# A change to a kernel

A Trainium2 kernel in raw Bass for eight cores. Each change is traced through the code before it is run; then its result is given, and at the end why.

## The inputs

From the reference program:

~~~python
D_MODEL = 2048
BATCH = 1
SEQ = 16384
DEPTH = 1
DEC_BATCH = 16
DEC_SEQ = 64
D_A = D_MODEL // 2
D_B = D_MODEL - D_A
CONV_A_W = 3
CONV_B_W = 31
D_IN = 3 * D_A + 2 * D_B
D_FF = 5632
EPS = 1e-6
def setup_inputs(seed: int = 0) -> dict:
    key = jax.random.key(seed)
    ks = jax.random.split(key, 20)
    f32 = jnp.float32
    nrm = lambda k, shape, scale: jax.random.normal(k, shape, f32) * scale
    gain = lambda k, shape: 1.0 + 0.01 * jax.random.normal(k, shape, f32)
    return {
        "x_prompt": nrm(ks[0], (BATCH, SEQ, D_MODEL), 1.0),
        "x_sample": nrm(ks[1], (DEC_BATCH, DEC_SEQ, D_MODEL), 1.0),
        "state_conv_a": nrm(ks[2], (DEPTH, DEC_BATCH, CONV_A_W - 1, D_A), 1.0),
        "state_conv_b": nrm(ks[3], (DEPTH, DEC_BATCH, CONV_B_W - 1, D_B), 1.0),
        "ffn1_norm": gain(ks[4], (DEPTH, D_MODEL)),
        "ffn1_w_gate": nrm(ks[5], (DEPTH, D_MODEL, D_FF), D_MODEL ** -0.5),
        "ffn1_w_up": nrm(ks[6], (DEPTH, D_MODEL, D_FF), D_MODEL ** -0.5),
        "ffn1_w_down": nrm(ks[7], (DEPTH, D_FF, D_MODEL), D_FF ** -0.5),
        "mix_norm": gain(ks[8], (DEPTH, D_MODEL)),
        "w_in": nrm(ks[9], (DEPTH, D_MODEL, D_IN), D_MODEL ** -0.5),
        "conv_a_w": nrm(ks[10], (DEPTH, CONV_A_W, D_A), CONV_A_W ** -0.5),
        "conv_b_w": nrm(ks[11], (DEPTH, CONV_B_W, D_B), CONV_B_W ** -0.5),
        "conv_b_bias": nrm(ks[12], (DEPTH, D_B), 0.01),
        "conv_b_ln_g": gain(ks[13], (DEPTH, D_B)),
        "conv_b_ln_b": nrm(ks[14], (DEPTH, D_B), 0.01),
        "w_out": nrm(ks[15], (DEPTH, D_A + D_B, D_MODEL), (D_A + D_B) ** -0.5),
        "ffn2_norm": gain(ks[16], (DEPTH, D_MODEL)),
        "ffn2_w_gate": nrm(ks[17], (DEPTH, D_MODEL, D_FF), D_MODEL ** -0.5),
        "ffn2_w_up": nrm(ks[18], (DEPTH, D_MODEL, D_FF), D_MODEL ** -0.5),
        "ffn2_w_down": nrm(ks[19], (DEPTH, D_FF, D_MODEL), D_FF ** -0.5),
        "final_norm": gain(jax.random.fold_in(key, 99), (D_MODEL,)),
    }
~~~

## The kernel

This version passes the check below. Parts that the changes do not touch are left out, as marked.

~~~python
import contextlib
import numpy as np
import concourse.bass as bass
import concourse.mybir as mybir
from concourse.bass_utils import run_bass_kernel_spmd
F32 = mybir.dt.float32
BF16 = mybir.dt.bfloat16
AF = mybir.ActivationFunctionType
ALU = mybir.AluOpType
P = 128
NCORES = 8
NPASS = 3
HALO = 32
SMP = 64
SA = 2
SB = 30
WA = 3
WB = 31
EPS = 1e-6
# ... lines 20 to 26 stand in the diff
        self.step, self.n, self.value, self.handle = step, 0, {}, None
    def up(self, *key):
        self.n += self.step
        assert self.value.setdefault(key, self.n) == self.n, key
        return self.handle, self.step
    def at(self, *key):
        return self.handle, self.value.get(key, 1) if self.handle is None else self.value[key]
    def end(self):
        return self.handle, max(self.value.values(), default=1)
# ... lines 36 to 40 left out
def build_program(D, FF, G, T):
    KC = D // P
    FC = FF // P
    NG = FC // G
    DA = D // 2
    CA = DA // P
    NCW = WA + WB + 3
    HN = T // 2
# ... lines 49 to 51 left out
    xin = dt("xin", [NPASS, P, KC, T], F32, kind="ExternalInput").ap()
    wgu = [dt(f"wgu{f}", [FC, 2, P, KC * P], F32, kind="ExternalInput").ap() for f in (1, 2)]
    wdn = [dt(f"wdn{f}", [NG * KC, P, G * P], F32, kind="ExternalInput").ap() for f in (1, 2)]
# ... lines 55 to 60 left out
    y_d = dt("y", [NPASS, P, KC, T], F32, kind="ExternalOutput").ap()
# ... lines 62 to 64 left out
    ym_d = dt("ym", [NPASS, P, KC, T], BF16, kind="Internal").ap()
    EXB = 3 * SB + T
    EXA = 3 * SA + T
    es = contextlib.ExitStack()
    sb = lambda name, shape, d: es.enter_context(nc.sbuf_tensor(name, shape, d))
    x = sb("x", [P, KC, T], F32)
    h = sb("h", [P, KC, T], BF16)
    ym = sb("ymix", [P, KC, T], BF16)
    actb = sb("actb", [P, G, T], BF16)
    w1 = sb("w1", [P, NW1, KC * P], BF16)
    w2 = sb("w2", [P, NW2, G * P], BF16)
    rows = sb("rows", [P, CA + 3, EXB], F32)
    exa = sb("exa", [P, EXA], F32)
    tmp = sb("tmp", [P, 4, HN], F32)
    sqt = sb("sqt", [P, 2, HN], F32)
    acc = sb("acc", [P, T], F32)
    rstd = sb("rstd", [P, T], F32)
    yst = sb("yst", [P, 2, T], BF16)
    nw = sb("nws", [P, 4, KC], F32)
# ... lines 84 to 86 left out
    sta = sb("sta", [P, CA, SA], F32)
    sinb = sb("sinb", [P, CA, 2, SB], F32)
    sina = sb("sina", [P, CA, 2, SA], F32)
    osta = sb("osta", [P, CA, 3, SA], F32)
    bank = [es.enter_context(nc.psum_tensor(f"bank{i}", [P, 512], F32)) for i in range(NBANK)]
# ... lines 92 to 98 stand in the diff
    nw_in = Sig(16)
    x_first = [Sig(16) for _ in range(KC)]
    x_in = [Sig(16) for _ in range(KC)]
# ... lines 102 to 114 stand in the diff
    bank_of = {}
    w1_last, w2_last = {}, {}
    own2 = [HALO if p == 0 else 0 for p in range(NPASS)]
    half1 = [(0, HN), (HN, HN)]
    def half2(p):
        ln = (T - own2[p]) // 2
        return [(own2[p], ln), (own2[p] + ln, ln)]
    norms = []
    for p in range(NPASS):
        norms += [("n1", p), ("n2", p)]
    for p in range(NPASS):
        norms += [("n3", p), ("nf", p)]
    gain = {"n1": 0, "n2": 1, "n3": 2, "nf": 3}
    def cols(nid, n):
        return half1[n] if nid[0] in ("n1", "n2") else half2(nid[1])[n]
# ... lines 130 to 135 left out
    def sq_order(nid):
        if nid == ("n1", 0):
            return [(d, n) for n in range(2) for d in range(KC)]
        if nid[0] == "n1":
            return [(d, n) for d in range(KC) for n in range(2)]
        if nid[0] == "n3":
            return out_order()
        return tail_order(KC, NW2)
    def tail_order(count, tail):
        out = [(d, n) for d in range(count - tail) for n in range(2)]
# ... lines 146 to 157 stand in the diff
        if p < NPASS - 1:
            segs = [(0, T, "zero" if p == 0 else "carry")]
        else:
            segs = [(0, T - 2 * SMP, "carry"), (T - 2 * SMP, SMP, "in0"), (T - SMP, SMP, "in1")]
        out, eo = [], 0
        for s0, ln, kd in segs:
# ... lines 164 to 179 stand in the diff
        return 6 if j >= J_TAP else 0
    def taps_down(q, g):
        return 0 if g > 1 else 2 if q < NPASS - 1 else 1
    def norm_tile(q):
        t = 2 * sum(sum(taps_mixer(q, c, 0)) for c in range(CA))
        for j in range(FC):
# ... lines 186 to 188 left out
            if (j + 1) % G == 0:
                t += KC * taps_down(q, j // G)
    J_LN = [norm_tile(q) for q in range(NPASS)]
    assert max(J_LN) + 9 + CA - 1 < FC and all((j + 6) % G for j in J_LN)
    def prog_pe(e):
        user = [None] * NBANK
        count = {"group": 0, "w1": 0, "w2": 0}
        def take(key, freed_by, freed_at):
            i = count["group"] % NBANK
            count["group"] += 1
            if user[i]:
                e.wait_ge(*user[i][0].at(*user[i][1]))
# ... lines 201 to 211 stand in the diff
                e.wait_ge(*w1_in[i % NW1].at(i))
            return lambda k: w1[:, i % NW1, k * P:(k + 1) * P]
        def w2_tile(i, first):
            if first:
                e.wait_ge(*w2_in[i % NW2].at(i))
            return lambda k: w2[:, i % NW2, k * P:(k + 1) * P]
        def norm_sum(nid, n):
            n0, nl = cols(nid, n)
            ps = take(("ones", nid, n), act, ("sd", nid, n))
            e.wait_ge(*dve.at("acc", nid, KC - 1, n))
            e.matmul(ps[:, 0:nl], lhsT=ones[:], rhs=acc[:, n0:n0 + nl], start=True, stop=True).then_inc(*mm.up("ones", nid, n))
        def ln_sum(q, n):
            n0, nl = half1[n]
            for name, src in (("lsum", lsum), ("lsq", lsq)):
                ps = take((name, q, n), dve, ("lmean", q, n) if name == "lsum" else ("lvar", q, n))
                e.wait_ge(*dve.at(name, q, CA - 1))
                e.matmul(ps[:, 0:nl], lhsT=ones[:], rhs=src[:, n0:n0 + nl], start=True, stop=True).then_inc(*mm.up(name, q, n))
        def ffn(p, f, q, nid_end):
            halves = half1 if f == 0 else half2(p)
# ... lines 231 to 239 stand in the diff
                        lhs = w1_tile(i, n == 0)
# ... lines 241 to 247 stand in the diff
                        if s == 0 and j == 0:
                            if nid == ("n1", 0):
                                norm_sum(nid, n)
                            elif f == 1 and n == 0:
                                norm_sum(nid, 1)
                    if q is not None and n == 1 and j == J_LN[q] + 5:
                        ln_sum(q, 0)
                        ln_sum(q, 1)
                v0 = count["w2"]
                for i, (d, n) in enumerate(down_order(g)):
                    n0, nl = halves[n]
                    ps = take(("down", p, f, g, d, n), dve, ("down", p, f, g, d, n))
                    lhs = w2_tile(v0 + d, n == 0)
# ... lines 261 to 267 stand in the diff
        def mixer(p):
            w0 = count["w1"]
            for c in range(CA):
                for n, (n0, nl) in enumerate(half1):
                    by_g, by_C = ((dve, "gr"), (dve, "cr")) if c == 0 else ((act, "sig"), (act, "cc"))
                    for s, (name, (by, at)) in enumerate((("u", (dve, "glu")), ("g", by_g), ("C", by_C),
                                                          ("v", (dve, "cv")), ("b", (dve, "ya")))):
                        i = w0 + 5 * c + s
                        ps = take((name, p, c, n), by, (at, p, c, n))
                        lhs = w1_tile(i, n == 0)
                        step = None
                        if s == 0 and c == 0:
# ... lines 280 to 290 stand in the diff
        def outp(p):
            w0 = count["w1"]
            for i, (d, n) in enumerate(out_order()):
                n0, nl = half2(p)[n]
                ps = take(("out", p, d, n), dve, ("out", p, d, n))
                lhs = w1_tile(w0 + d, n == 0)
                step = (lambda k: ym_in[k // 4].at(p)) if d == 0 and n == 0 else None
                group(("out", p, d, n), ps, n0, nl, lhs, ym, KC, step)
                w1_last[w0 + d] = ("out", p, d, n)
                if i == 0 and p:
                    norm_sum(("nf", p - 1), 1)
                if i == 2 * (KC - TAIL_O) + TAIL_O + 1:
                    norm_sum(("n3", p), 0)
            count["w1"] += KC
        e.wait_ge(*dve.at("ones"))
        for p in range(NPASS):
            ffn(p, 0, p - 1 if p else None, ("n2", p))
            mixer(p)
        for p in range(NPASS):
            outp(p)
            ffn(p, 1, NPASS - 1 if p == 0 else None, ("nf", p))
        norm_sum(("nf", NPASS - 1), 1)
    def act_square(e, nid, d, n):
        n0, nl = cols(nid, n)
        if nid[0] == "n1":
            e.wait_ge(*(x_in if nid[1] or n else x_first)[d].at("n1", nid[1]))
        elif nid[0] == "n3":
            e.wait_ge(*dve.at("out", nid[1], d, n))
        else:
            e.wait_ge(*dve.at("down", nid[1], 0 if nid[0] == "n2" else 1, NG - 1, d, n))
        if d == 0:
            if norm_before(nid):
                e.wait_ge(*mm.at("ones", norm_before(nid), 1))
# ... lines 324 to 330 left out
    def act_raw(e, nid, d, n):
        n0, nl = cols(nid, n)
        p = nid[1]
        if nid == ("n1", 0):
            e.wait_ge(*nw_in.end())
        elif nid[0] == "n1":
            e.wait_ge(*mm.at("b", p - 1, CA - 1, n))
        elif nid[0] == "n2":
            e.wait_ge(*mm.at("up", p, 0, FC - 1, 1))
        else:
            e.wait_ge(*(mm.at("up", p - 1, 1, FC - 1, 1) if p else mm.at("b", NPASS - 1, CA - 1, 1)))
        e.activation(out=h[:, d, n0:n0 + nl], in_=x[:, d, n0:n0 + nl], func=AF.Identity,
                     scale=nw[:, gain[nid[0]], d:d + 1]).then_inc(*act.up("raw", nid, d, n))
    def act_root(e, nid, n):
        n0, nl = cols(nid, n)
        prev = norm_before(nid)
        if prev:
            e.wait_ge(*dve.at("y" if prev[0] == "nf" else "h", prev, KC - 1, 1))
        e.wait_ge(*mm.at("ones", nid, n))
        e.activation(out=rstd[:, n0:n0 + nl], in_=bank[bank_of[("ones", nid, n)]][:, 0:nl], func=AF.Ln,
                     scale=1.0 / D, bias=EPS).then_inc(*act.up("sd", nid, n))
        e.wait_ge(*act.at("sd", nid, n))
# ... lines 353 to 372 stand in the diff
                    e.wait_ge(*mm.at("gate", p, f, j, n))
                    e.wait_ge(*dve.at("act", p, f, *before[k - 4]))
                    src = bank[bank_of[("gate", p, f, j, n)]][:, 0:nl]
                before.append((j, n))
                e.activation(out=tmp[:, k % 4, 0:nl], in_=src, func=AF.Silu).then_inc(*act.up("silu", p, f, j, n))
                k += 1
                if q is not None:
                    act_ln(e, q, j, n)
            if g == NG - 1:
                for i, (d, n) in enumerate(down_order(g)):
# ... lines 383 to 389 stand in the diff
        if 0 <= c < CA:
            e.wait_ge(*all_taps(q))
            if c >= 3:
# ... lines 393 to 395 left out
        if j == J_LN[q] + 7:
# ... lines 397 to 402 left out
            e.activation(out=lsq[:, n0:n0 + nl], in_=lt0[:, n0:n0 + nl], func=AF.Exp,
                         scale=-0.5).then_inc(*act.up("lrs", q, n))
        c = j - (J_LN[q] + 9)
        if 0 <= c < CA and n == 1:
            e.wait_ge(*dve.at("lcv", q, c))
            e.wait_ge(*(ym_out[c % 2].at(q, c - 2, 1) if c >= 2 else ym_out[c % 2].at(q, CA - 2 + c, 0)))
            e.activation(out=yst[:, c % 2, :], in_=cvo[c], func=AF.Silu, scale=cw[:, c, WA + WB + 1:WA + WB + 2],
                         bias=cw[:, c, WA + WB + 2:WA + WB + 3]).then_inc(*act.up("yb", q, c))
    def act_mixer(e, p):
        act_root(e, ("n2", p), 1)
        for c in range(CA):
            for n, (n0, nl) in enumerate(half1):
                last = c == CA - 1 and n == 1 and p + 1 < NPASS
                if last:
                    for d in range(KC // 2):
                        act_raw(e, ("n1", p + 1), d, 0)
                if c == 0:
                    e.wait_ge(*dve.at("gr", p, c, n))
                    src = tmp[:, n, 0:nl]
                else:
                    e.wait_ge(*mm.at("g", p, c, n))
                    e.wait_ge(*dve.at("glu", p, c - 1, n))
                    src = bank[bank_of[("g", p, c, n)]][:, 0:nl]
                e.activation(out=tmp[:, n, 0:nl], in_=src, func=AF.Sigmoid).then_inc(*act.up("sig", p, c, n))
                if last:
                    for d in range(KC // 2, KC):
                        act_raw(e, ("n1", p + 1), d, 0)
# ... lines 430 to 442 stand in the diff
            for d in range(KC):
                act_raw(e, ("n1", p + 1), d, 1)
    def next_chunks(c, n):
        d = (2 * (c - 5) + n) * KC // 4
        return range(d, d + KC // 4)
    def prog_act(e):
        for d in range(KC):
            act_square(e, ("n1", 0), d, 0)
            act_raw(e, ("n1", 0), d, 0)
        act_root(e, ("n1", 0), 0)
        for p in range(NPASS):
            act_ffn(e, p, 0, p - 1 if p else None, ("n2", p))
            act_mixer(e, p)
        for p in range(NPASS):
            for i, (d, n) in enumerate(out_order()):
                act_square(e, ("n3", p), d, n)
                act_raw(e, ("n3", p), d, n)
                if i == 2 * (KC - TAIL_O) + TAIL_O + 1:
# ... lines 461 to 467 stand in the diff
        if d > 0:
            k = sq_no(nid, d, n)
            if d > 1:
                e.wait_ge(*dve.at("acc", nid, d - 1, n))
            e.tensor_tensor(out=acc[:, n0:n0 + nl], in0=acc[:, n0:n0 + nl], in1=sqt[:, k % 2, 0:nl],
                            op=ALU.add).then_inc(*dve.up("acc", nid, d, n))
            dve.value[("sqadd", k)] = dve.value[("acc", nid, d, n)]
# ... lines 475 to 481 stand in the diff
                                   op0=ALU.mult, op1=ALU.mult).then_inc(*dve.up("h", nid, d, n))
    def dve_times(e, what, out, in0, in1):
        e.tensor_tensor(out=out, in0=in0, in1=in1, op=ALU.mult).then_inc(*dve.up(*what))
        e.wait_ge(*dve.at(*what))
    def dve_down(e, p, f, g, d, n):
        n0, nl = (half1 if f == 0 else half2(p))[n]
        xs = x[:, d, n0:n0 + nl]
        e.wait_ge(*mm.at("down", p, f, g, d, n))
        if g > 0:
            e.wait_ge(*dve.at("down", p, f, g - 1, d, n))
        e.scalar_tensor_tensor(out=xs, in0=bank[bank_of[("down", p, f, g, d, n)]][:, 0:nl], scalar=0.5, in1=xs,
                               op0=ALU.mult, op1=ALU.add).then_inc(*dve.up("down", p, f, g, d, n))
    def taps(e, q, done, count):
        last = q == NPASS - 1
        for t in range(done["taps"], min(done["taps"] + count, TAPS)):
            done["taps"] += 1
            c, k = divmod(t, WB)
            if last:
                ln, e1 = T - 2 * SMP, SB + T - 2 * SMP
                parts = [(rows[:, c, k:k + ln], cvo[c][:, 0:ln]),
                         (rows[:, c, e1:e1 + 2 * (SB + SMP)].rearrange("p (s w) -> p s w", w=SB + SMP)[:, :, k:k + SMP],
                          cvo[c][:, ln:T].rearrange("p (s w) -> p s w", w=SMP))]
            else:
                parts = [(rows[:, c, k:k + T], cvo[c])]
            for i, (src, dst) in enumerate(parts):
                if k == 0:
                    e.wait_ge(*dve.at("past", q, c))
                    e.wait_ge(*dve.at("glu", q, c, 1))
                    if i == 0 and c > 0:
                        e.wait_ge(*dve.at("tap", q, c - 1, WB - 1, len(parts) - 1))
                        if last:
                            e.wait_ge(*ob_out[c - 1].end())
                        else:
                            e.wait_ge(*dve.at("keep", q, c - 1))
                    e.tensor_scalar(out=dst, in0=src, scalar1=cw[:, c, WA:WA + 1], scalar2=cw[:, c, WA + WB:WA + WB + 1],
                                    op0=ALU.mult, op1=ALU.add).then_inc(*dve.up("tap", q, c, k, i))
# ... lines 518 to 523 left out
    def dve_ln(e, q, done, j, n):
        taps(e, q, done, taps_tile(q, j) // 2)
        if j == J_LN[q]:
            if n == 0 and q == NPASS - 1:
                e.wait_ge(*ob_out[CA - 1].end())
# ... lines 529 to 540 left out
        if j == J_LN[q] + 6:
            n0, nl = half1[n]
            e.wait_ge(*mm.at("lsum", q, n))
            e.wait_ge(*mm.at("lsum", q, 1))
            e.tensor_scalar(out=lsum[:, n0:n0 + nl], in0=bank[bank_of[("lsum", q, n)]][:, 0:nl], scalar1=1.0 / DA,
                            scalar2=None, op0=ALU.mult).then_inc(*dve.up("lmean", q, n))
            e.wait_ge(*dve.at("lmean", q, n))
            e.tensor_tensor(out=lt0[:, n0:n0 + nl], in0=lsum[:, n0:n0 + nl], in1=lsum[:, n0:n0 + nl],
                            op=ALU.mult).then_inc(*dve.up("lmsq", q, n))
            e.wait_ge(*dve.at("lmsq", q, n))
            e.wait_ge(*mm.at("lsq", q, n))
            e.scalar_tensor_tensor(out=lt1[:, n0:n0 + nl], in0=bank[bank_of[("lsq", q, n)]][:, 0:nl], scalar=1.0 / DA,
                                   in1=lt0[:, n0:n0 + nl], op0=ALU.mult, op1=ALU.subtract).then_inc(*dve.up("lvar", q, n))
        c = j - (J_LN[q] + 9)
        if 0 <= c < CA and n == 0:
            e.wait_ge(*act.at("lrs", q, 1))
            e.tensor_tensor(out=cvo[c], in0=cvo[c], in1=lsum, op=ALU.subtract).then_inc(*dve.up("lc", q, c))
            e.wait_ge(*dve.at("lc", q, c))
            e.tensor_tensor(out=cvo[c], in0=cvo[c], in1=lsq, op=ALU.mult).then_inc(*dve.up("lcv", q, c))
    def dve_ffn(e, p, f, q, done, nid_end):
        halves = half1 if f == 0 else half2(p)
# ... lines 562 to 578 stand in the diff
                    if k >= 4:
                        e.wait_ge(*dve.at("act", p, f, *before[k - 4]))
                    elif f == 0 and p > 0 or f == 1 and p == 0:
                        e.wait_ge(*dve.at("ya", p - 1 if f == 0 else NPASS - 1, CA - 1, 1))
                    elif f == 1:
                        e.wait_ge(*dve.at("act", p - 1, 1, FC - 1, 1))
# ... lines 585 to 591 stand in the diff
                                in1=bank[bank_of[("up", p, f, j, n)]][:, 0:nl], op=ALU.mult).then_inc(*dve.up("act", p, f, j, n))
                before.append((j, n))
                k += 1
                if q is not None:
                    dve_ln(e, q, done, j, n)
            for i, (d, n) in enumerate(down_order(g)):
                dve_down(e, p, f, g, d, n)
                if g < NG - 1:
                    if q is not None and (taps_down(q, g) == 2 or n == 1):
                        taps(e, q, done, min(taps_down(q, g), 1))
                    continue
# ... lines 603 to 616 stand in the diff
    def dve_mixer(e, p, done):
        segb, sega = segments(p, SB), segments(p, SA)
        done["taps"] = 0
        for c in range(CA):
# ... lines 621 to 623 left out
            for i, (s0, ln, kd, eo) in enumerate(segb):
# ... lines 625 to 632 left out
            for i, (s0, ln, kd, eo) in enumerate(sega):
                dst = exa[:, eo:eo + SA]
                if kd == "zero":
                    t = e.memset(dst, 0.0)
                else:
                    t = e.tensor_copy(out=dst, in_=sta[:, c, :] if kd == "carry" else sina[:, c, int(kd[-1]), :])
# ... lines 639 to 645 stand in the diff
                    e.wait_ge(*act.at("rstd", ("n2", p), n))
                    e.wait_ge(*dve.at("act", p, 0, FC - 1, 1))
                    e.wait_ge(*mm.at("g", p, c, n))
                    e.tensor_tensor(out=t0, in0=bank[bank_of[("g", p, c, n)]][:, 0:nl], in1=r,
                                    op=ALU.mult).then_inc(*dve.up("gr", p, c, n))
                e.wait_ge(*act.at("sig", p, c, n))
                if c == 0:
                    dve_times(e, ("sr", p, n), t0, t0, r)
                pcs = pieces(n, segb)
                for i, (bo, ln, tc, sg) in enumerate(pcs):
                    ec = sg[3] + SB + (tc - sg[0])
                    t = e.tensor_tensor(out=rows[:, c, ec:ec + ln], in0=bank[bank_of[("u", p, c, n)]][:, bo:bo + ln],
                                        in1=tmp[:, n, bo:bo + ln], op=ALU.mult)
                t.then_inc(*dve.up("glu", p, c, n))
# ... lines 660 to 671 stand in the diff
                                        in1=tmp[:, 2 + n, bo:bo + ln], op=ALU.mult)
# ... lines 673 to 678 stand in the diff
                        o = tmp[:, 2 + n, bo:bo + ln]
                        if k == 0:
                            t = e.tensor_scalar(out=o, in0=exa[:, ec:ec + ln], scalar1=cw[:, c, 0:1], scalar2=None,
                                                op0=ALU.mult)
                        else:
                            t = e.scalar_tensor_tensor(out=o, in0=exa[:, ec:ec + ln], scalar=cw[:, c, k:k + 1], in1=o,
                                                       op0=ALU.mult, op1=ALU.add)
# ... lines 686 to 700 stand in the diff
                        for m in range(2):
                            dve_add(e, ("n1", p + 1), d, m)
            e.wait_ge(*dve.at("glu", p, c, 1))
            if p < NPASS - 1:
                e.tensor_copy(out=stb[:, c, :], in_=rows[:, c, T:T + SB])
                e.tensor_copy(out=sta[:, c, :], in_=exa[:, T:T + SA]).then_inc(*dve.up("keep", p, c))
            else:
                for i, (s0, ln, kd, eo) in enumerate(sega):
                    t = e.tensor_copy(out=osta[:, c, i, :], in_=exa[:, eo + ln:eo + ln + SA])
                t.then_inc(*dve.up("keep", p, c))
    def prog_dve(e):
        done = {"taps": 0}
        e.memset(ones[:], 1.0).then_inc(*dve.up("ones"))
        for d in range(KC):
            dve_add(e, ("n1", 0), d, 0)
        e.wait_ge(*nw_in.end())
        for p in range(NPASS):
            dve_ffn(e, p, 0, p - 1 if p else None, done, ("n2", p))
            if p == 0:
                e.wait_ge(*cst.end())
            dve_mixer(e, p, done)
        for p in range(NPASS):
            order = out_order()
            for i, (d, n) in enumerate(order):
                n0, nl = half2(p)[n]
                e.wait_ge(*mm.at("out", p, d, n))
                before = x[:, d, n0:n0 + nl]
                if p == 0 or d >= len(pre):
                    e.wait_ge(*x_in[d].at("x1", p))
                else:
                    before = pre[d][:, n0:n0 + nl]
                    e.wait_ge(*x_pre[d].at(p))
                    e.wait_ge(*y_first[d].at(p - 1))
                    if n == 1:
                        e.wait_ge(*x_out[d].at("y", p - 1))
                e.tensor_tensor(out=x[:, d, n0:n0 + nl], in0=bank[bank_of[("out", p, d, n)]][:, 0:nl],
                                in1=before, op=ALU.add).then_inc(*dve.up("out", p, d, n))
                if i >= 1:
                    dve_add(e, ("n3", p), *order[i - 1])
            dve_add(e, ("n3", p), *order[-1])
            dve_ffn(e, p, 1, NPASS - 1 if p == 0 else None, done, ("nf", p))
            dve_out(e, ("nf", p), 0, KC, 1)
    def prog_pool(e):
        count = {"w1": 0, "w2": 0}
        def load1(src):
            i = count["w1"]
            count["w1"] += 1
            if i >= NW1:
                e.wait_ge(*mm.at(*w1_last[i - NW1]))
            e.dma_start(out=w1[:, i % NW1, :], in_=src).then_inc(*w1_in[i % NW1].up(i))
        def load2(src):
            i = count["w2"]
            count["w2"] += 1
            if i >= NW2:
                e.wait_ge(*mm.at(*w2_last[i - NW2]))
            e.dma_start(out=w2[:, i % NW2, :], in_=src).then_inc(*w2_in[i % NW2].up(i))
        def ffn(f, loaded=0):
            for g in range(NG):
                for i in range(max(2 * g * G, loaded), 2 * (g + 1) * G):
                    load1(wgu[f][i // 2, i % 2])
                for d in range(KC):
                    load2(wdn[f][g * KC + d])
        for i in range(2):
# ... lines 764 to 777 stand in the diff
            e.dma_start(out=x[:, d, 0:HN], in_=xin[0, :, d, 0:HN]).then_inc(*x_first[d].up("n1", 0))
        for d in range(KC):
            e.dma_start(out=x[:, d, HN:T], in_=xin[0, :, d, HN:T]).then_inc(*x_in[d].up("n1", 0))
        e.dma_start(out=cw[:].rearrange("p c k -> p (c k)"), in_=cw_d).then_inc(*cst.up(1))
        e.dma_start(out=sinb[:].rearrange("p c s k -> p (c s k)"), in_=sb_d).then_inc(*cst.up(2))
        e.dma_start(out=sina[:].rearrange("p c s k -> p (c s k)"), in_=sa_d).then_inc(*cst.up(3))
        for p in range(NPASS):
            if p:
                store_yb(e, p - 1)
            for d in range(KC):
                e.wait_ge(*dve.at("down", p, 0, NG - 1, d, 1))
                e.dma_start(out=x1_d[p, :, d, :], in_=x[:, d, :]).then_inc(*x_out[d].up("x1", p))
            for c in range(CA):
                if 1 <= c <= 4:
                    for d in range(4 * c - 4, 4 * c):
                        e.wait_ge(*dve.at("h", ("n2", p), d, 1))
                        e.wait_ge(*x_out[d].at("x1", p))
                        if p + 1 < NPASS:
                            e.dma_start(out=x[:, d, :], in_=xin[p + 1, :, d, :]).then_inc(*x_in[d].up("n1", p + 1))
                        else:
                            e.dma_start(out=x[:, d, :], in_=x1_d[0, :, d, :]).then_inc(*x_in[d].up("x1", 0))
                if p == NPASS - 1 and c == 4:
                    load_ym(e, 0)
                if p == NPASS - 1:
                    e.wait_ge(*dve.at("glu", p, c, 1))
                    for i, (s0, ln, kd, eo) in enumerate(segments(p, SB)):
# ... lines 804 to 810 stand in the diff
        for p in range(NPASS):
            if p == 0:
                store_yb(e, NPASS - 1)
            if p + 1 < NPASS:
                load_ym(e, p + 1)
            if p + 1 < NPASS:
                for d in range(len(pre)):
                    if p == 0:
                        e.wait_ge(*act.at("yb", NPASS - 1, CA - 1))
                        e.wait_ge(*dve.at("lcv", NPASS - 1, CA - 1))
                    else:
                        e.wait_ge(*dve.at("out", p, d, 1))
# ... lines 823 to 829 stand in the diff
                for d in range(len(pre), KC):
                    e.wait_ge(*y_first[d].at(p))
                    e.wait_ge(*x_out[d].at("y", p))
                    e.dma_start(out=x[:, d, :], in_=x1_d[p + 1, :, d, :]).then_inc(*x_in[d].up("x1", p + 1))
# ... lines 834 to 853 stand in the diff
        s.n, s.handle = 0, es.enter_context(nc.semaphore(name))
    with es:
        with nc.Block() as block:
            @block.tensor
            def _(e):
                prog_pe(e)
            @block.scalar
            def _(e):
                prog_act(e)
            @block.vector
            def _(e):
                prog_dve(e)
            @block.gpsimd
            def _(e):
                prog_pool(e)
            @block.sync
            def _(e):
                prog_sp(e)
    return nc
def prep_inputs(inp, G):
    f = lambda a: np.ascontiguousarray(np.asarray(a, dtype=np.float32))
    xp = f(inp["x_prompt"])[0]
    xs = f(inp["x_sample"])
    SEQ, D = xp.shape
    KC = D // P
    DA = D // 2
    CA = DA // P
    FC = inp["ffn1_w_gate"].shape[-1] // P
    NG = FC // G
    PT = SEQ // NCORES
    T = (HALO + PT + 2 * SMP) // NPASS
# ... lines 885 to 925 left out
    CA = DA // P
# ... lines 927 to 943 left out
def kernel(**inputs):
    D = inputs["x_prompt"].shape[-1]
    FF = inputs["ffn1_w_gate"].shape[-1]
    G = pick_group(FF // P)
# ... lines 948 to 951 left out
~~~

## The check

Each version is built for the chip and then run in the instruction-level simulator with its race detector on. The run must end, and the outputs must be finite and agree with the reference within bounds. A version can fail by a data race, a semaphore race, a deadlock, NaN or inf, wrong values, a read of memory that it has not written, or a refusal by the build. The simulator fills memory that was never written with NaN and refuses most reads of bytes that still belong to an earlier tile.

## Change 1, to the kernel above

~~~diff
--- before.py
+++ after.py
@@ -20,7 +20,6 @@
 NW1 = 6
 NW2 = 5
 NBANK = 8
-LEAD = 3
 TAIL_O = 4
 class Sig:
     def __init__(self, step=1):
@@ -92,7 +91,7 @@
     cvo = [rows[:, (c - 1) % (CA + 1), 0:T] for c in range(CA)]
     pre = [rows[:, d, 0:T] for d in range(CA + 3)] + [exa[:, 0:T]]
     lsum, lsq, lt0, lt1 = rows[:, CA - 1, 0:T], rows[:, CA + 1, 0:T], rows[:, CA + 2, 0:T], exa[:, 0:T]
-    mm, act, dve = Sig(), Sig(), Sig()
+    mm, act, dve, pool = Sig(), Sig(), Sig(), Sig()
     w1_in = [Sig(16) for _ in range(NW1)]
     w2_in = [Sig(16) for _ in range(NW2)]
     cst = Sig(16)
@@ -102,13 +101,14 @@
     x_pre = [Sig(16) for _ in range(CA + 4)]
     x_out = [Sig(16) for _ in range(KC)]
     y_first = [Sig(16) for _ in range(KC)]
+    y_last = [Sig(16) for _ in range(KC)]
     ym_in = [Sig(16) for _ in range(4)]
     ym_out = [Sig(16) for _ in range(2)]
     ob_out = [Sig(16) for _ in range(CA)]
     oa_out = Sig(16)
-    sigs = {"mm": mm, "act": act, "dve": dve, "cst": cst, "nw_in": nw_in, "oa_out": oa_out}
+    sigs = {"mm": mm, "act": act, "dve": dve, "pool": pool, "cst": cst, "nw_in": nw_in, "oa_out": oa_out}
     for name, many in (("w1_in", w1_in), ("w2_in", w2_in), ("x_first", x_first), ("x_in", x_in),
-                       ("x_pre", x_pre), ("x_out", x_out), ("y_first", y_first), ("ym_in", ym_in),
+                       ("x_pre", x_pre), ("x_out", x_out), ("y_first", y_first), ("y_last", y_last), ("ym_in", ym_in),
                        ("ym_out", ym_out), ("ob_out", ob_out)):
         for i, s in enumerate(many):
             sigs[f"{name}{i}"] = s
@@ -146,12 +146,17 @@
         return out + [(d, n) for n in range(2) for d in range(count - tail, count)]
     def lead_order(j0, count):
         return [(j, n) for n in range(2) for j in range(j0, j0 + count)]
-    def ffn_order(g):
+    def lead(nid):
+        return 2 if nid == ("n1", 0) else 3
+    def ffn_order(nid, g):
         if g == 0:
-            return lead_order(0, LEAD) + lead_order(LEAD, 2) + [(j, n) for j in range(LEAD + 2, G) for n in range(2)]
+            m = lead(nid)
+            return lead_order(0, m) + lead_order(m, 2) + [(j, n) for j in range(m + 2, G) for n in range(2)]
         return [(j, n) for j in range(g * G, (g + 1) * G) for n in range(2)]
     def out_order():
         return lead_order(0, NW1) + tail_order(KC, TAIL_O)[2 * NW1:]
+    def others(p, d):
+        return p == NPASS - 1 and d % 3 == 2
     def down_order(g):
         return tail_order(KC, NW2 if g == NG - 1 else 0)
     def segments(p, S):
@@ -164,16 +169,18 @@
             out.append((s0, ln, kd, eo))
             eo += S + ln
         return out
-    def pieces(n, segs):
+    def skip(p, n):
+        return HALO - SA if p == 0 and n == 0 else 0
+    def pieces(n, segs, off=0):
         n0, nl = half1[n]
         res = []
         for sg in segs:
-            a, b = max(n0, sg[0]), min(n0 + nl, sg[0] + sg[1])
+            a, b = max(n0 + off, sg[0]), min(n0 + nl, sg[0] + sg[1])
             if a < b:
                 res.append((a - n0, b - a, a, sg))
         return res
     TAPS = CA * WB
-    J_TAP = LEAD + 1
+    J_TAP = 4
     def taps_mixer(q, c, n):
         return {0: (0, 0), 1: (0, 0), 5: (2, 3), 6: (2, 3)}.get(c, (4, 4))
     def taps_tile(q, j):
@@ -201,11 +208,11 @@
             user[i] = (freed_by, freed_at)
             bank_of[key] = i
             return bank[i]
-        def group(key, ps, n0, nl, lhs, rhs, nk, stepwise=None):
+        def group(key, ps, n0, nl, lhs, rhs, nk, stepwise=None, off=0):
             for k in range(nk):
                 if stepwise is not None:
                     e.wait_ge(*stepwise(k))
-                t = e.matmul(ps[:, 0:nl], lhsT=lhs(k), rhs=rhs[:, k, n0:n0 + nl], start=(k == 0), stop=(k == nk - 1))
+                t = e.matmul(ps[:, off:nl], lhsT=lhs(k), rhs=rhs[:, k, n0 + off:n0 + nl], start=(k == 0), stop=(k == nk - 1))
             t.then_inc(*mm.up(*key))
         def w1_tile(i, first):
             if first:
@@ -231,9 +238,9 @@
             nid = ("n1", p) if f == 0 else ("n3", p)
             w0 = count["w1"]
             for g in range(NG):
-                for j, n in ffn_order(g):
+                for j, n in ffn_order(nid, g):
                     n0, nl = halves[n]
-                    raw = j < LEAD
+                    raw = j < lead(nid)
                     for s, name, freed in ((0, "gate", (dve, "gr") if raw else (act, "silu")), (1, "up", (dve, "act"))):
                         i = w0 + 2 * j + s
                         ps = take((name, p, f, j, n), freed[0], (freed[1], p, f, j, n))
@@ -241,7 +248,7 @@
                         step = None
                         if s == 0 and j == 0:
                             step = lambda k: act.at("raw", nid, k, n)
-                        elif s == 0 and j == LEAD:
+                        elif s == 0 and j == lead(nid):
                             step = lambda k: dve.at("h", nid, k, n)
                         group((name, p, f, j, n), ps, n0, nl, lhs, h, KC, step)
                         w1_last[i] = (name, p, f, j, n)
@@ -261,7 +268,7 @@
                     step = (lambda k: dve.at("act", p, f, g * G + k, n)) if d == 0 else None
                     group(("down", p, f, g, d, n), ps, n0, nl, lhs, actb, G, step)
                     w2_last[v0 + d] = ("down", p, f, g, d, n)
-                    if g == NG - 1 and i == 2 * (KC - NW2) + NW2 + 1:
+                    if g == NG - 1 and i == 2 * (KC - NW2) + NW2 + (nid_end[0] == "n2"):
                         norm_sum(nid_end, 0)
                 count["w2"] += KC
             count["w1"] += 2 * FC
@@ -280,11 +287,11 @@
                             step = lambda k: act.at("raw", ("n2", p), k, n)
                         elif s == 0 and c == 1:
                             step = lambda k: dve.at("h", ("n2", p), k, n)
-                        group((name, p, c, n), ps, n0, nl, lhs, h, KC, step)
+                        group((name, p, c, n), ps, n0, nl, lhs, h, KC, step, skip(p, n) if s > 1 else 0)
                         w1_last[i] = (name, p, c, n)
                         if c == 0 and s == 0 and n == 0:
                             norm_sum(("n2", p), 1)
-                        if c == CA - 1 and s == 2 and n == 0 and p + 1 < NPASS:
+                        if c == CA - 1 and s == 4 and n == 0 and p + 1 < NPASS:
                             norm_sum(("n1", p + 1), 0)
                             norm_sum(("n1", p + 1), 1)
             count["w1"] += NWIN
@@ -353,20 +360,21 @@
         e.activation(out=rstd[:, n0:n0 + nl], in_=rstd[:, n0:n0 + nl], func=AF.Exp,
                      scale=-0.5).then_inc(*act.up("rstd", nid, n))
     def head_chunks(j):
-        return range((0, 4, 10)[j], (4, 10, KC)[j])
+        return range((0, 6)[j], (6, KC)[j])
     def act_ffn(e, p, f, q, nid_end):
         halves = half1 if f == 0 else half2(p)
+        nid = ("n1", p) if f == 0 else ("n3", p)
         k, before = 0, []
         for g in range(NG):
-            for j, n in ffn_order(g):
+            for j, n in ffn_order(nid, g):
                 n0, nl = halves[n]
-                if p == 0 and f == 0 and j < LEAD and n == 0:
+                if p == 0 and f == 0 and j < lead(nid) and n == 0:
                     for d in head_chunks(j):
                         act_square(e, ("n1", 0), d, 1)
                         act_raw(e, ("n1", 0), d, 1)
                 elif p == 0 and f == 0 and j == 0 and n == 1:
                     act_root(e, ("n1", 0), 1)
-                if j < LEAD:
+                if j < lead(nid):
                     e.wait_ge(*dve.at("gr", p, f, j, n))
                     src = tmp[:, k % 4, 0:nl]
                 else:
@@ -383,7 +391,7 @@
                     act_square(e, nid_end, d, n)
                     if nid_end[0] == "n2":
                         act_raw(e, nid_end, d, n)
-                    if i == 2 * (KC - NW2) + NW2 + 1:
+                    if i == 2 * (KC - NW2) + NW2 + (nid_end[0] == "n2"):
                         act_root(e, nid_end, 0)
     def act_ln(e, q, j, n):
         c = 2 * (j - J_LN[q]) + n
@@ -430,13 +438,14 @@
                 if c > 0:
                     e.wait_ge(*mm.at("C", p, c, n))
                     e.wait_ge(*dve.at("ya", p, c - 1, n))
-                    e.activation(out=tmp[:, 2 + n, 0:nl], in_=bank[bank_of[("C", p, c, n)]][:, 0:nl],
+                    o = skip(p, n)
+                    e.activation(out=tmp[:, 2 + n, o:nl], in_=bank[bank_of[("C", p, c, n)]][:, o:nl],
                                  func=AF.Identity).then_inc(*act.up("cc", p, c, n))
                 if p + 1 < NPASS and c in (5, 6):
                     for d in next_chunks(c, n):
                         for m in range(2):
                             act_square(e, ("n1", p + 1), d, m)
-                if p + 1 < NPASS and c == CA - 1 and n == 0:
+                if last:
                     act_root(e, ("n1", p + 1), 0)
                     act_root(e, ("n1", p + 1), 1)
         if p + 1 < NPASS:
@@ -461,7 +470,22 @@
                     act_root(e, ("n3", p), 0)
             act_root(e, ("n3", p), 1)
             act_ffn(e, p, 1, NPASS - 1 if p == 0 else None, ("nf", p))
+            if p == NPASS - 1:
+                act_last(e, 0)
             act_root(e, ("nf", p), 1)
+        act_last(e, 1)
+        n0, nl = half2(NPASS - 1)[1]
+        for d in range(1, KC, 2):
+            e.wait_ge(*(act if others(NPASS - 1, d) else dve).at("y", ("nf", NPASS - 1), d, 1))
+            e.dma_start(out=y_d[NPASS - 1, :, d, n0:n0 + nl], in_=x[:, d, n0:n0 + nl]).then_inc(
+                *y_last[d].up(0))
+    def act_last(e, n):
+        n0, nl = half2(NPASS - 1)[n]
+        for d in range(KC):
+            if others(NPASS - 1, d):
+                e.wait_ge(*pool.at("yr", d, n))
+                e.activation(out=x[:, d, n0:n0 + nl], in_=x[:, d, n0:n0 + nl], func=AF.Identity,
+                             scale=nw[:, 3, d:d + 1]).then_inc(*act.up("y", ("nf", NPASS - 1), d, n))
     def dve_add(e, nid, d, n):
         n0, nl = cols(nid, n)
         e.wait_ge(*act.at("sq", nid, d, n))
@@ -475,7 +499,7 @@
     def dve_h(e, nid, n):
         n0, nl = cols(nid, n)
         e.wait_ge(*act.at("rstd", nid, n))
-        e.wait_ge(*(mm.at("b", nid[1], 0, n) if nid[0] == "n2" else mm.at("up", nid[1], 0 if nid[0] == "n1" else 1, LEAD - 1, n)))
+        e.wait_ge(*(mm.at("b", nid[1], 0, n) if nid[0] == "n2" else mm.at("up", nid[1], 0 if nid[0] == "n1" else 1, lead(nid) - 1, n)))
         for d in range(KC):
             g = nw[:, gain[nid[0]], d:d + 1]
             e.scalar_tensor_tensor(out=h[:, d, n0:n0 + nl], in0=x[:, d, n0:n0 + nl], scalar=g, in1=rstd[:, n0:n0 + nl],
@@ -562,17 +586,17 @@
         nid = ("n1", p) if f == 0 else ("n3", p)
         k, before = 0, []
         for g in range(NG):
-            for j, n in ffn_order(g):
+            for j, n in ffn_order(nid, g):
                 n0, nl = halves[n]
                 t = tmp[:, k % 4, 0:nl]
-                if p == 0 and f == 0 and j < LEAD and n == 0:
+                if p == 0 and f == 0 and j < lead(nid) and n == 0:
                     for d in head_chunks(j):
                         dve_add(e, nid, d, 1)
                 if j == 0 and n == 1:
                     dve_h(e, nid, 0)
-                elif j == LEAD and n == 0:
+                elif j == lead(nid) and n == 0:
                     dve_h(e, nid, 1)
-                if j < LEAD:
+                if j < lead(nid):
                     r = rstd[:, n0:n0 + nl]
                     e.wait_ge(*act.at("rstd", nid, n))
                     e.wait_ge(*mm.at("gate", p, f, j, n))
@@ -585,7 +609,7 @@
                     e.tensor_tensor(out=t, in0=bank[bank_of[("gate", p, f, j, n)]][:, 0:nl], in1=r,
                                     op=ALU.mult).then_inc(*dve.up("gr", p, f, j, n))
                 e.wait_ge(*act.at("silu", p, f, j, n))
-                if j < LEAD:
+                if j < lead(nid):
                     dve_times(e, ("sr", p, f, j, n), t, t, r)
                 e.wait_ge(*mm.at("up", p, f, j, n))
                 e.tensor_tensor(out=actb[:, j - g * G, n0:n0 + nl], in0=t,
@@ -603,14 +627,18 @@
                 if i >= 1:
                     dve_add(e, nid_end, *down_order(g)[i - 1])
                 r = i - (2 * (KC - NW2) + NW2)
-                if nid_end[0] == "nf" and r >= 2:
-                    dve_out(e, nid_end, 5 * (r - 2), 5 * (r - 1) if r < NW2 - 1 else KC, 0)
+                if nid_end[0] == "nf" and r in (2, 3):
+                    dve_out(e, nid_end, 2 * r - 4, 2 * r - 2, 0)
             if g == NG - 1:
                 dve_add(e, nid_end, *down_order(g)[-1])
+                if nid_end[0] == "nf":
+                    dve_out(e, nid_end, 4, KC, 0)
     def dve_out(e, nid, d0, d1, n):
         n0, nl = cols(nid, n)
         e.wait_ge(*act.at("rstd", nid, n))
         for d in range(d0, d1):
+            if others(nid[1], d):
+                continue
             e.wait_ge(*act.at("sq", nid, d, n))
             e.scalar_tensor_tensor(out=x[:, d, n0:n0 + nl], in0=x[:, d, n0:n0 + nl], scalar=nw[:, 3, d:d + 1],
                                    in1=rstd[:, n0:n0 + nl], op0=ALU.mult, op1=ALU.mult).then_inc(*dve.up("y", nid, d, n))
@@ -639,7 +667,9 @@
             t.then_inc(*dve.up("pasta", p, c))
             for n in range(2):
                 n0, nl = half1[n]
-                t0, t1, r = tmp[:, n, 0:nl], tmp[:, 2 + n, 0:nl], rstd[:, n0:n0 + nl]
+                off = skip(p, n)
+                t0, r = tmp[:, n, 0:nl], rstd[:, n0:n0 + nl]
+                t1, r1 = tmp[:, 2 + n, off:nl], rstd[:, n0 + off:n0 + nl]
                 if (c, n) in ((0, 1), (1, 0)):
                     dve_h(e, ("n2", p), c)
                 if c == 0:
@@ -660,12 +690,12 @@
                 taps(e, p, done, taps_mixer(p, c, n)[0])
                 if c == 0:
                     e.wait_ge(*mm.at("C", p, c, n))
-                    dve_times(e, ("cr", p, c, n), t1, bank[bank_of[("C", p, c, n)]][:, 0:nl], r)
-                    dve_times(e, ("cr2", p, n), t1, t1, r)
+                    dve_times(e, ("cr", p, c, n), t1, bank[bank_of[("C", p, c, n)]][:, off:nl], r1)
+                    dve_times(e, ("cr2", p, n), t1, t1, r1)
                 else:
                     e.wait_ge(*act.at("cc", p, c, n))
                 e.wait_ge(*mm.at("v", p, c, n))
-                pcs = pieces(n, sega)
+                pcs = pieces(n, sega, off)
                 for i, (bo, ln, tc, sg) in enumerate(pcs):
                     ec = sg[3] + SA + (tc - sg[0])
                     t = e.tensor_tensor(out=exa[:, ec:ec + ln], in0=bank[bank_of[("v", p, c, n)]][:, bo:bo + ln],
@@ -673,6 +703,9 @@
                 t.then_inc(*dve.up("cv", p, c, n))
                 e.wait_ge(*dve.at("pasta", p, c))
                 e.wait_ge(*dve.at("cv", p, c, n))
+                off += SA if off else 0
+                t1, r1 = tmp[:, 2 + n, off:nl], rstd[:, n0 + off:n0 + nl]
+                pcs = pieces(n, sega, off)
                 for k in range(WA):
                     for i, (bo, ln, tc, sg) in enumerate(pcs):
                         ec = sg[3] + k + (tc - sg[0])
@@ -686,15 +719,15 @@
                     t.then_inc(*dve.up("tapa", p, c, n, k))
                     e.wait_ge(*dve.at("tapa", p, c, n, k))
                 if c == 0:
-                    dve_times(e, ("tr", p, n), t1, t1, r)
+                    dve_times(e, ("tr", p, n), t1, t1, r1)
                 e.wait_ge(*mm.at("b", p, c, n))
                 if n == 0:
                     if c >= 2:
                         e.wait_ge(*ym_out[c % 2].at(p, c - 2, 0))
                     elif p > 0:
                         e.wait_ge(*ym_out[c % 2].at(p - 1, CA - 2 + c, 1))
-                e.tensor_tensor(out=yst[:, c % 2, n0:n0 + nl], in0=tmp[:, 2 + n, 0:nl],
-                                in1=bank[bank_of[("b", p, c, n)]][:, 0:nl], op=ALU.mult).then_inc(*dve.up("ya", p, c, n))
+                e.tensor_tensor(out=yst[:, c % 2, n0 + off:n0 + nl], in0=t1, in1=bank[bank_of[("b", p, c, n)]][:, off:nl],
+                                op=ALU.mult).then_inc(*dve.up("ya", p, c, n))
                 taps(e, p, done, taps_mixer(p, c, n)[1])
                 if p + 1 < NPASS and c in (5, 6):
                     for d in next_chunks(c, n):
@@ -764,14 +797,24 @@
             load1(wgu[0][0, i])
         for d in range(KC - 4, KC):
             e.wait_ge(*x_first[d].end())
+        for i in range(2, 4):
+            load1(wgu[0][i // 2, i % 2])
+        for d in range(KC - 4, KC):
+            e.wait_ge(*x_in[d].at("n1", 0))
         for p in range(NPASS):
-            ffn(0, 2 if p == 0 else 0)
+            ffn(0, 4 if p == 0 else 0)
             for i in range(NWIN):
                 load1(win[i])
         for p in range(NPASS):
             for d in range(KC):
                 load1(wout[d])
             ffn(1)
+        for n, (n0, nl) in enumerate(half2(NPASS - 1)):
+            e.wait_ge(*act.at("rstd", ("nf", NPASS - 1), n))
+            for d in range(KC):
+                if others(NPASS - 1, d):
+                    xs = x[:, d, n0:n0 + nl]
+                    e.tensor_tensor(out=xs, in0=xs, in1=rstd[:, n0:n0 + nl], op=ALU.mult).then_inc(*pool.up("yr", d, n))
     def prog_sp(e):
         e.dma_start(out=nw[:].rearrange("p a k -> p (a k)"), in_=nw_d).then_inc(*nw_in.up(0))
         for d in range(KC):
@@ -804,7 +847,8 @@
                         a = eo + ln
                         e.dma_start(out=ob_d[c, i], in_=rows[:, c, a:a + SB]).then_inc(*ob_out[c].up(i))
                 e.wait_ge(*dve.at("ya", p, c, 1))
-                e.dma_start(out=ym_d[p, :, c, :], in_=yst[:, c % 2, :]).then_inc(*ym_out[c % 2].up(p, c, 0))
+                a = own2[p]
+                e.dma_start(out=ym_d[p, :, c, a:T], in_=yst[:, c % 2, a:T]).then_inc(*ym_out[c % 2].up(p, c, 0))
             if p == NPASS - 1:
                 e.wait_ge(*dve.at("keep", p, CA - 1))
                 e.dma_start(out=oa_d, in_=osta[:].rearrange("p c s k -> p (c s k)")).then_inc(*oa_out.up(0))
@@ -823,7 +867,9 @@
                     e.dma_start(out=pre[d], in_=x1_d[p + 1, :, d, :]).then_inc(*x_pre[d].up(p + 1))
             for n, (n0, nl) in enumerate(half2(p)):
                 for d in range(KC):
-                    e.wait_ge(*dve.at("y", ("nf", p), d, n))
+                    if p == NPASS - 1 and n == 1 and d % 2:
+                        continue
+                    e.wait_ge(*(act if others(p, d) else dve).at("y", ("nf", p), d, n))
                     e.dma_start(out=y_d[p, :, d, n0:n0 + nl], in_=x[:, d, n0:n0 + nl]).then_inc(
                         *(x_out[d].up("y", p) if n else y_first[d].up(p)))
             if p + 1 < NPASS:
@@ -834,20 +880,24 @@
         for d in range(KC):
             e.wait_ge(*x_out[d].end())
             e.wait_ge(*y_first[d].end())
+            if d % 2:
+                e.wait_ge(*y_last[d].end())
         for s in range(CA):
             e.wait_ge(*ob_out[s].end())
         e.wait_ge(*oa_out.end())
     def store_yb(e, q):
         for c in range(CA):
             e.wait_ge(*act.at("yb", q, c))
-            e.dma_start(out=ym_d[q, :, CA + c, :], in_=yst[:, c % 2, :]).then_inc(*ym_out[c % 2].up(q, c, 1))
+            a = own2[q]
+            e.dma_start(out=ym_d[q, :, CA + c, a:T], in_=yst[:, c % 2, a:T]).then_inc(*ym_out[c % 2].up(q, c, 1))
     def load_ym(e, p):
         for s in range(2):
             e.wait_ge(*ym_out[s].at(p, CA - 2 + s, 1))
         if p:
             e.wait_ge(*mm.at("out", p - 1, KC - 1, 1))
+        a = own2[p]
         for i in range(4):
-            e.dma_start(out=ym[:, 4 * i:4 * i + 4, :], in_=ym_d[p, :, 4 * i:4 * i + 4, :]).then_inc(*ym_in[i].up(p))
+            e.dma_start(out=ym[:, 4 * i:4 * i + 4, a:T], in_=ym_d[p, :, 4 * i:4 * i + 4, a:T]).then_inc(*ym_in[i].up(p))
     for prog in (prog_pe, prog_act, prog_dve, prog_pool, prog_sp):
         prog(Blank())
     for name, s in sigs.items():
~~~

### Trace

1. Hunks in order.
 - `LEAD` goes; `lead(nid)` gives 2 for `("n1", 0)` and 3 elsewhere.
 - `pool` and 16 `y_last` signals are added.
 - `ffn_order(nid, g)` and `others(p, d)` are added; `others` is true for d = 2, 5, 8, 11, 14 of pass 2.
 - `skip`, `pieces(..., off)` and `group(..., off)` narrow the C, v and b columns. `J_TAP` becomes the literal 4.
 - The `nf` sum and root move from i = 28 to 27. The `n1` sums of the next pass move from s = 2 to s = 4, and their roots to `last`.
 - `head_chunks` gets two chunks. `act_last` and late stores are added on the scalar queue.
 - `dve_out` is split differently and skips `others`. The mixer takes `off`.
 - Pool loads four first weights early and multiplies x by `rstd`.
 - SP narrows the `ym_d` transfers and skips odd last stores.

2. Sizes. T = (32 + 2048 + 128) / 3 = 736, HN = 368, KC = 16, CA = 8. `half2(0)` is (32, 352), (384, 352); `half2(2)` is (0, 368), (368, 368). Signals total 4 + 3 + 11 + 16·5 + 12 + 4 + 2 + 8 = 124, below the 256 semaphores the Trainium skill's overview gives for the core, of which some are reserved.

3. Lead of 2. For `("n1", 0)` group 0 runs (0,0) (1,0) (0,1) (1,1) (2,0) (3,0) (2,1) (3,1), then j = 4 on. Could normalized h overwrite raw h too early? `dve_h(e, nid, 0)` sits at j = 0, n = 1 and waits for `up` at `lead(nid) - 1` = 1, n = 0, the last raw reader of those columns. `dve_h(e, nid, 1)` at j = 2, n = 0 waits for `up` (1, 1). PE at j = 2 waits `dve.at("h", nid, k, n)` for each n. All three programs use the same `lead`.

4. Does `before[k - 4]` exist once scalar reads PSUM directly? The first such k is 4 (j = 2), so `before[0]` exists. With lead 3 it is k = 6. Head chunks are 0–5 at j = 0 and 6–15 at j = 1, matching on scalar and vector; `act_root(e, ("n1", 0), 1)` follows at j = 0, n = 1 and PE emits its ones sum right after that gate group. Banks: gate, ones, up, gate, up, gate, ones, up fill 0–7; the ninth group waits `gr` (0,0), already reachable.

5. First weights. Pool issues tiles 0, 1, then waits x_first, issues 2, 3 as `wgu[0][1, 0]` and `[1, 1]`, waits x_in, and `ffn(0, 4)` starts at 4. The x_in loads on SP carry no wait before them, so nothing cycles. The next increment on `x_in[d]` comes only from a DMA that SP issues after the pass 0 work that needed the first load, so the wait for 16 has one meaning.

6. Skipped columns, p = 0, n = 0, off = 30. C, v, b write PSUM columns 30–367. `cc` reads `[:, o:nl]` with o = 30; for c = 0, `cr` and `cr2` use t1, r1 from 30. `pieces(n, sega, 30)` gives bo = 30, ln = 338, so exa[32:370] is written.

7. Does a tap read exa[2:32], which nobody writes then? `off += SA if off else 0` gives 32 and the pieces are rebuilt: ln = 336, tap k reads exa[32 + k : 368 + k], at most 34:370. All written. Half n = 1 begins at exa[368 + k], also written. Output token 32 takes stored tokens 30, 31, 32, as a width-3 causal filter needs. `t1`, `r1`, b and `yst` then use 32–367 consistently.

8. Does anything read yst[0:32] or those `ym_d` columns? The store uses `a = own2[p]` = 32, `load_ym` likewise, and `outp` reads `half2(0)` from 32. The b-branch writes yst whole. For p = 1, 2 a is 0. The carry reads exa[736:738], written by n = 1. No unwritten read follows.

9. Moved `n1` sums. With u of (6,1) at 0, the sequence is u g C v b, u g C v b, ones, ones at 10, 11. Ones at 10 reuses the bank of C (6,1), freed by `cc`; 11 reuses v. The next pass's `up` at 18 waits `sd`, which scalar issues after `cc` (7,1). That `cc` needs group 14 and `ya` (6,1), both earlier. The gate before it waits raw h, issued before `cc`. So the waits run one way. The rstd overwrite waits for `h` of `n2` at (15, 1), after every c = 0 use of rstd on vector.

10. `nf` at i = 27. `down_order` has 22 interleaved items, then d = 11–15 for n = 0 at i = 22–26, then n = 1. PE's sum after group 27 needs `acc` (15, 0), which vector adds at i = 27 after `dve_down` 27. Scalar squares item 27, then runs the root. Vector first waits for rstd at i = 29, after adding item 28, and scalar issues the root before square 28. Chunks 0–1, 2–3, 4–15 cover every d once. For `n2` the value stays 28.

11. Pool multiply. Could it meet a `dve_down` write or a square still reading x? It waits rstd of n; that follows the ones matmul, which follows `acc` (15, n), chained through every square and so every last `down`. Vector skips those d. Both operands are SBUF float32, legal for GpSimd in this multiply; the Trainium skill bars GpSimd from PSUM. The d are distinct, so the Q7 cross-core hazard of the Trainium skill's GPSIMD page does not arise: no Pool instruction reads another's output.

12. Scalar waits `yr` (d, n) before scaling x by gain; `nw_in` was waited at its start. `act_last(e, 0)` precedes `act_root(nf, 1)`: Pool needs only rstd of n = 0 and its weight loads, all freed by finished matmuls. The root for n = 1 writes rstd columns 368–735 and Pool's n = 0 multiplies read 0–367, so these are disjoint.

13. Stores. SP skips n = 1 odd d in pass 2; scalar stores exactly those, waiting `act` y for d = 5, 11 and `dve` y for the others. SP waits `act` y for all `others` of n = 0 and for the even ones of n = 1. Is a missing `dve` "y" key asked for? `act_root` asks only for (15, 1) of passes 0 and 1, where `others` is false. SP ends on `y_last` of odd d.

14. Whether unprinted lines still name `LEAD` cannot be seen. The riskiest new access is the exa read of pass 0, closed by the rebuilt pieces with off = 32; next is Pool's write to x, closed by the wait on rstd. No fault was found, so the forecast is that the check is met.

Verdict before the run: it passes the check (chance of passing: 88 in 100).

### Result

The version passed the check. It also gave the right result on a Trainium2 chip.

## Why change 1 passed

A near version deadlocked:

~~~text
DeadlockException: Deadlock detected!
simulate(): machine quiescent with 5 timeline(s) still parked — deadlock:
  Core 0: DVE waits for SP, SP waits for ACT, ACT waits for PE, PE waits for DVE.
  Core 0: DVE is stuck at I-40198 (EventSemaphore, just before kernel.py:728): ym_out1 (Sem199) is 0 and must be >= 16. SP I-50620 (DMACopy, kernel.py:850) would add 16, but comes 9 instructions after I-50611, where SP is stuck; 23 more instructions would add to it.
[cut]
~~~

From that version to this one:

~~~diff
--- before.py
+++ after.py
@@ -102,4 +102,5 @@
     x_out = [Sig(16) for _ in range(KC)]
     y_first = [Sig(16) for _ in range(KC)]
+    y_last = [Sig(16) for _ in range(KC)]
     ym_in = [Sig(16) for _ in range(4)]
     ym_out = [Sig(16) for _ in range(2)]
@@ -108,5 +109,5 @@
     sigs = {"mm": mm, "act": act, "dve": dve, "pool": pool, "cst": cst, "nw_in": nw_in, "oa_out": oa_out}
     for name, many in (("w1_in", w1_in), ("w2_in", w2_in), ("x_first", x_first), ("x_in", x_in),
-                       ("x_pre", x_pre), ("x_out", x_out), ("y_first", y_first), ("ym_in", ym_in),
+                       ("x_pre", x_pre), ("x_out", x_out), ("y_first", y_first), ("y_last", y_last), ("ym_in", ym_in),
                        ("ym_out", ym_out), ("ob_out", ob_out)):
         for i, s in enumerate(many):
@@ -478,5 +479,5 @@
             e.wait_ge(*(act if others(NPASS - 1, d) else dve).at("y", ("nf", NPASS - 1), d, 1))
             e.dma_start(out=y_d[NPASS - 1, :, d, n0:n0 + nl], in_=x[:, d, n0:n0 + nl]).then_inc(
-                *x_out[d].up("y", NPASS - 1))
+                *y_last[d].up(0))
     def act_last(e, n):
         n0, nl = half2(NPASS - 1)[n]
@@ -880,4 +881,6 @@
             e.wait_ge(*x_out[d].end())
             e.wait_ge(*y_first[d].end())
+            if d % 2:
+                e.wait_ge(*y_last[d].end())
         for s in range(CA):
             e.wait_ge(*ob_out[s].end())
~~~

The easiest place to break is the new scalar-queue store, which raises `*y_last[d].up(0)`. The deciding rule comes from the code. `up` hands out counts in the order in which the programs are traced, `(prog_pe, prog_act, prog_dve, prog_pool, prog_sp)`, not in the order in which they run. A `Sig` therefore gives true counts only when one queue raises it, or when its tracing order is its run order.

The near version raised `x_out[d].up("y", NPASS - 1)` on the scalar queue. For odd d that last store took count 16, which pushed `("x1", 0)` to 32. At run time the x1 store of pass 0 brings the semaphore only to 16, so SP waits for 32 at d = 1.

The message fits. From that wait, one DMA for d = 1, three instructions each for d = 2 and 3, the `ya` wait and the store make 9, the distance printed for `ym_out1`. DVE's wait for 16 is then `ym_out[c % 2].at(p, c - 2, 0)` at c = 3 of pass 0. The part of the message shown does not name SP's semaphore, but the distance of 9 picks out the wait at d = 1, and `SP waits for ACT` agrees: the count still missing there is the one assigned to the scalar queue's store.

With `y_last`, only SP raises `x_out`, and `y_last[d].end()` still covers the moved stores.

The trace in hindsight. The forecast was right. Step 13 came nearest to the real risk: it lists which queue stores and waits for which d, and it ends on `y_last`. It never asks which queue raises each signal, or how `up` numbers counts raised from two queues, so the reason for `y_last` is missing.

Steps 7 and 11 close two other new accesses: reads of exa from 32 to 369, and Pool's multiply behind the `rstd` wait. Step 14 left open whether unprinted lines still name `LEAD`; the successful build and run settle that. Step 9's claim about the rstd overwrite rests partly on `norm_before`, which is not printed.

To carry over. When a change moves a DMA to another queue, check which queues raise its semaphore, and whether the counts assigned while tracing match the order in which the increments occur at run time.
